# A change to a kernel

A Trainium2 kernel in raw Bass. Each change is traced through the code before it is run; then its result is given, and at the end why.

## The inputs

From the reference program:

~~~python
D_MODEL = 1024
BATCH = 1
SEQ = 1024
DEPTH = 2
DEC_BATCH = 8
DEC_SEQ = 8
PAST_LEN = 1024
PAGE_SIZE = 128
N_A_LAYERS = DEPTH // 2
N_B_LAYERS = DEPTH - N_A_LAYERS
D_CONV = D_MODEL
CONV_W = 3
N_HEADS = 16
HEAD_DIM = 64
D_ATT = N_HEADS * HEAD_DIM
D_PLE = 256
Q_BLOCK = 128
EPS = 1e-6
NEG_INF = -1e30
kernel_name = "yoco_shortconv_forgetting_attention_step"
_drawn_inputs = setup_inputs
def setup_inputs(seed: int = 0) -> dict:
    key = jax.random.key(seed)
    ks = jax.random.split(key, 24)
    f32 = jnp.float32
    n_pages = PAST_LEN // PAGE_SIZE
    n_pool = (5 * DEC_BATCH * n_pages) // 4
    nrm = lambda k, shape, s: jax.random.normal(k, shape, f32) * s
    x_prompt = nrm(ks[0], (BATCH, SEQ, D_MODEL), 1.0)
    x_sample = nrm(ks[1], (DEC_BATCH, DEC_SEQ, D_MODEL), 1.0)
    p_prompt = nrm(ks[2], (DEPTH, BATCH, SEQ, D_PLE), 1.0)
    p_sample = nrm(ks[3], (DEPTH, DEC_BATCH, DEC_SEQ, D_PLE), 1.0)
    state_conv = nrm(ks[4], (N_A_LAYERS, DEC_BATCH, CONV_W - 1, D_CONV), 1.0)
    cache_k = nrm(ks[5], (n_pool, PAGE_SIZE, N_HEADS, HEAD_DIM), 1.0)
    cache_v = nrm(ks[6], (n_pool, PAGE_SIZE, N_HEADS, HEAD_DIM), 1.0)
    head_bias = 2.0 + 4.0 * jax.random.uniform(ks[7], (N_HEADS,), f32)
    cache_logf = jax.nn.log_sigmoid(head_bias + nrm(ks[8], (n_pool, PAGE_SIZE, N_HEADS), 1.0))
    page_table = jax.random.permutation(ks[9], n_pool)[:DEC_BATCH * n_pages].reshape(
        DEC_BATCH, n_pages).astype(jnp.int32)
    norm_a = 1.0 + nrm(ks[10], (N_A_LAYERS, D_MODEL), 0.02)
    w_in_a = nrm(ks[11], (N_A_LAYERS, D_MODEL, 4 * D_CONV), D_MODEL ** -0.5)
    conv_w_a = nrm(ks[12], (N_A_LAYERS, CONV_W, D_CONV), CONV_W ** -0.5)
    w_out_a = nrm(ks[13], (N_A_LAYERS, D_CONV, D_MODEL), 0.5 * D_CONV ** -0.5)
    norm_kv = 1.0 + nrm(ks[14], (D_MODEL,), 0.02)
    w_kv = nrm(ks[15], (D_MODEL, 2 * D_ATT + N_HEADS), D_MODEL ** -0.5)
    b_f = 2.0 + 4.0 * jax.random.uniform(ks[16], (N_HEADS,), f32)
    norm_b = 1.0 + nrm(ks[17], (N_B_LAYERS, D_MODEL), 0.02)
    w_in_b = nrm(ks[18], (N_B_LAYERS, D_MODEL, 2 * D_ATT), D_MODEL ** -0.5)
    w_out_b = nrm(ks[19], (N_B_LAYERS, D_ATT, D_MODEL), 0.5 * D_ATT ** -0.5)
    w_ple_proj = nrm(ks[20], (DEPTH, D_PLE, D_MODEL), 0.5 * D_PLE ** -0.5)
    w_ple_gate = nrm(ks[21], (DEPTH, D_MODEL, D_MODEL), D_MODEL ** -0.5)
    norm_f = 1.0 + nrm(ks[22], (D_MODEL,), 0.02)
    return {
        "x_prompt": x_prompt, "x_sample": x_sample, "p_prompt": p_prompt, "p_sample": p_sample,
        "state_conv": state_conv, "cache_k": cache_k, "cache_v": cache_v, "cache_logf": cache_logf,
        "page_table": page_table,
        "norm_a": norm_a, "w_in_a": w_in_a, "conv_w_a": conv_w_a, "w_out_a": w_out_a,
        "norm_kv": norm_kv, "w_kv": w_kv, "b_f": b_f,
        "norm_b": norm_b, "w_in_b": w_in_b, "w_out_b": w_out_b,
        "w_ple_proj": w_ple_proj, "w_ple_gate": w_ple_gate, "norm_f": norm_f,
    }
def setup_inputs(seed=0):
    import zlib
    import numpy as np
    out = dict(_drawn_inputs(seed))
    spreads = {}
    factors = {'norm_kv': 2.871, 'norm_b': 8.0, 'norm_f': 2.824}
    for name, (base, spread) in spreads.items():
        noise = np.random.default_rng([zlib.crc32(name.encode()), seed]).standard_normal(out[name].shape)
        drawn = base * np.exp(spread * noise) if base else spread * noise
        out[name] = __import__('jax').numpy.asarray(drawn.astype(out[name].dtype))
    for name, factor in factors.items():
        out[name] = (out[name] * factor).astype(out[name].dtype)
    return out
~~~

## The kernel

This version passes the check below. Parts that the changes do not touch are left out, as marked.

~~~python
from contextlib import ExitStack
import numpy as np
import concourse.bass as bass
from concourse import mybir
F32 = mybir.dt.float32
F32R = mybir.dt.float32r
BF16 = mybir.dt.bfloat16
I32 = mybir.dt.int32
ALU = mybir.AluOpType
ACT = mybir.ActivationFunctionType
AXX = mybir.AxisListType.X
P = 128
D = 1024
KC = D // P
SEQ, DB, DS = 1024, 8, 8
NS = DB * DS
TT = SEQ + NS
PLE, PC = 256, 2
H, HD = 16, 64
NPAIR = H // 2
# ... lines 21 to 24 left out
SCALE = HD ** -0.5
# ... lines 26 to 30 left out
G_A, G_KV, G_B, G_F, G_CW, G_ST, G_N = 0, 1, 2, 3, 4, 7, 24
N_A1, N_A2, N_A3, N_F, N_B1, N_B2, N_B3, N_END = 0, 32, 40, 48, 49, 81, 89, 97
# ... lines 33 to 35 left out
B_B2 = B_B1 + 96
# ... lines 37 to 47 left out
PIECES = 48
assert sum(x[1] for x in STEPS if x[0] == "D") == PIECES
P_OFF = [sum((x + 1) * P for x in range(qb)) for qb in range(2 * QG + 1)]
# ... lines 51 to 57 stand in the diff
}
START = {name: n for per in LEAD.values() for name, n in per.items()}
def f(x):
    return x.bitcast(F32)
def program(nc, a, o, d):
    es = ExitStack()
    with es:
        def sb(ctx, name, shape, dt=F32):
            return ctx.enter_context(nc.sbuf_tensor(name, shape, dt))
        def sem(name):
            return es.enter_context(nc.semaphore(name))
        raw = sb(es, "w_raw", [P, 2, KC + PC, P])
        whi = sb(es, "w_hi", [P, 2, KC + PC, P], F32R)
        wlo = sb(es, "w_lo", [P, 2, KC + PC, P], F32R)
        ident = sb(es, "ident", [P, P])
        ones = sb(es, "ones", [P, P])
        tri = sb(es, "tri", [P, P])
        identb = sb(es, "identb", [P, P], BF16)
        maskb = sb(es, "maskb", [P, P], BF16)
        same = sb(es, "same", [NS, NS])
        maskQ = sb(es, "maskQ", [NS, NS], BF16)
# ... lines 79 to 84 stand in the diff
        sl.close()
        qd = sb(es, "qd", [P, NPAIR, DB, 2 * DS])
        knT = sb(es, "knT", [P, NPAIR, NS])
        zsS = sb(es, "zsS", [P, NPAIR, NS])
        vnew = sb(es, "vnew", [NS, D])
        lfn = sb(es, "lfn", [P, 9, H])
        cn = sb(es, "cn", [NS, H])
        sh = ExitStack()
# ... lines 93 to 119 stand in the diff
        QA = sb(s1, "QA", [P, 2, SEQ], F32R)
        QB = sb(s1, "QB", [HD + AUG, 2, SEQ], F32R)
        VS = sb(s1, "VS", [P, PAGES, 2, P], F32R)
# ... lines 123 to 127 left out
        zf = sb(s1, "zf", [P, TT])
        yT = sb(s1, "yT", [P, TT])
# ... lines 130 to 157 left out
        Osb = sb(s2, "Osb", [P, 2, P])
        s2.close()
# ... lines 160 to 176 stand in the diff
        sems = {k: sem(k) for k in names}
        def loaded(n0, per=2, i=0):
            return 32 * (n0 // 2 + 1) + 16 * per * i
        block = es.enter_context(nc.Block())
# ... lines 181 to 183 left out
        w_kv, w_in_b, w_out_b = wv(a["w_kv"]), wv(a["w_in_b"][0]), wv(a["w_out_b"][0])
# ... lines 185 to 194 left out
        o_yp = o["y_prompt"][0].rearrange("(t p) c -> p t c", p=P)
        o_ys = o["y_sample"].rearrange("b t c -> (b t) c")
# ... lines 197 to 203 left out
        def at_pair(t, j):
            return t[:, bass.ds(j, 1)]
        @block.sync
        def _(sp):
# ... lines 208 to 210 left out
            for src, r, n in ((a["norm_a"][0:1, :], G_A, 1), (row(a["norm_kv"]), G_KV, 1),
# ... lines 212 to 214 left out
                sp.dma_start(sZ[r:r + n, 0:D], src).then_inc(sems["in_rows"], 16)
            sp.dma_start(Y[:, 4:8, 0:D], x_p[:, 4:8, :]).then_inc(sems["in_x1"], 16)
            sp.dma_start(sA[0:NS, 0:D], x_s).then_inc(sems["in_x2"], 16)
# ... lines 218 to 224 left out
            def load(n, par, src, proj=None, cols=P):
                sp.wait_ge(sems["w_split"], START["w_split"] + n - 1)
                sp.sem_inc(sems["sp_step"], 1)
                if proj is None:
                    for c in (0, 4):
                        sp.dma_start(raw[:, par, c:c + 4, 0:cols], src[:, c:c + 4, :]).then_inc(sems[f"w_in{par}"], 16)
# ... lines 231 to 238 stand in the diff
                for dst, src in ((sA[:, 0:D], p_p[r][:, 0:4, :]), (sZ[:, 0:D], p_p[r][:, 4:8, :])):
                    sp.dma_start(dst.rearrange("p (t c) -> p t c", c=PLE), src).then_inc(sems[f"ple{r}_in"], 16)
                sp.dma_start(sU[0:NS, 0:PLE], p_s[r]).then_inc(sems[f"ple{r}_in"], 16)
# ... lines 242 to 245 left out
            with sp.Fori(0, KC) as j:
                for t in range(4):
                    load(4 * j + t, t % 2, w_in_a[:, :, bass.ds(A1_COLS[t] + P * j, P)])
                    with nc.allow_non_contiguous_dma(reason="16 log forget values per row"):
                        for pg in (2 * t, 2 * t + 1):
                            sp.dma_start(at_pair(LFP[:, pg], j).rearrange("p b h -> p (b h)"), cl[page(j, pg), :]).then_inc(sems["s_logf"], 16)
            load_out(N_A2, w_out_a)
# ... lines 253 to 260 stand in the diff
            for k in range(KC):
                sp.dma_start(d["x"][k], X[:, k, :]).then_inc(sems["x_parked"], 16)
            load(N_B1, N_B1 % 2, w_kv[:, :, 0:P])
# ... lines 264 to 279 left out
                sp.wait_ge(sems["kv_nat"], 6 * j + 3 * t + 3)
                sp.sem_inc(sems["sp_step"], 1)
                o_p, o_s = o_kv[t]
                sp.dma_start(o_p[:, :, bass.ds(P * j, P)], KN[:, 0:8, :]).then_inc(sems["kv_out"], 16)
                sp.dma_start(o_s[:, bass.ds(P * j, P)], KN[0:NS, 8, :]).then_inc(sems["kv_out"], 16)
# ... lines 285 to 295 left out
            def half1(j, more):
# ... lines 297 to 301 left out
                sp.wait_ge(sems["o_done"], START["o_done"] + 4 * j + 4)
                sp.sem_inc(sems["sp_step"], 1)
                sp.dma_start(d["y"][bass.ds(j, 1)].rearrange("a p n -> (a p) n"), yT[:, 0:SEQ]).then_inc(sems["y_out"], 16)
# ... lines 305 to 317 left out
            half1(NPAIR - 1, False)
            sp.wait_ge(sems["y_out"], START["y_out"] + 16 * NPAIR)
            sp.wait_ge(sems["kv_out"], START["kv_out"] + 64 * NPAIR)
# ... lines 321 to 326 stand in the diff
                    if pg == 0:
                        sp.wait_ge(sems["s_pv"], START["s_pv"] + b)
# ... lines 329 to 335 left out
                    sp.sem_inc(sems["sp_step"], 1)
                    sp.dma_start(Kr[:, pg, :], ck[rows, :]).then_inc(sems[f"k_in{pg}"], 16)
# ... lines 338 to 355 stand in the diff
        def _(g):
            g.memset(ones[:, :], 1.0)
            g.memset(ident[:, :], 0.0)
# ... lines 359 to 382 left out
            g.drain().then_inc(sems["const_ready"], 1)
            def gain(par, r, count, done=None):
# ... lines 385 to 412 left out
            for t in range(1, 4):
                gain_b1(0, t)
# ... lines 415 to 420 stand in the diff
                pe.sem_inc(sems[k], n)
            mm, tp = pe.matmul, pe.transpose
            def tile(n, par, bank, free, hr=None, k0=0, nk=KC, hi=Hhi, lo=Hlo):
                pe.wait_ge(sems["w_split"], START["w_split"] + n + 1)
# ... lines 425 to 435 left out
            pe.wait_ge(sems["const_ready"], 1)
# ... lines 437 to 440 left out
            for k in range(KC):
                for h_ in range(2):
                    if k == 0:
                        pe.wait_ge(sems[f"in_x{h_}"], 16)
                    else:
                        pe.wait_ge(sems[("x_act", "x_dve")[h_]], (k, 2 * k - 1)[h_])
                    for i in range(4):
                        last = tp(PS[:, h_, i * P:(i + 1) * P], Y[:, 4 * h_ + i, k * P:(k + 1) * P], ident[:, :])
                    last.then_inc(sems["x_turned"], 1)
# ... lines 450 to 456 stand in the diff
            with pe.Fori(0, KC) as j:
                for t in range(4):
                    free = [lambda b: pe.wait_ge(sems["dve_evac"], START["dve_evac"] + 6 * j - 3 + b + 1), lambda b: pe.wait_ge(sems["act_evac"], 6 * j + b + 1),
                            lambda b: pe.wait_ge(sems["dve_evac"], START["dve_evac"] + 6 * j + b + 1), lambda b: pe.wait_ge(sems["act_evac"], 6 * j + 3 + b + 1)][t]
                    tile(4 * j + t, t % 2, 0, free, hr=0)
            def out_tiles(n0, ed0, hr):
                with pe.Fori(0, KC // 2) as i:
                    for u in range(2):
                        tile(n0 + 2 * i + u, (n0 + u) % 2, 0,
                             lambda b: pe.wait_ge(sems["dve_evac"], START["dve_evac"] + ed0 + 6 * i + 3 * u - 3 + b + 1), hr=hr)
            def feed(r, n0, ea0, ed0, hr):
# ... lines 468 to 479 left out
                pe.wait_ge(sems["dve_evac"], START["dve_evac"] + ed0)
                with pe.Fori(0, KC // 2) as i:
                    for u in range(2):
                        n, par = n0 + 2 * i + u, (n0 + u) % 2
                        tile(n, par, 0, lambda b: pe.wait_ge(sems["act_evac"], ea0 + 6 * i + 3 * u - 3 + b + 1), hr=hr)
                        tile(n, par, 3, lambda b: pe.wait_ge(sems["dve_evac"], START["dve_evac"] + ed0 + 6 * i + 3 * u - 3 + b + 1),
                             k0=KC, nk=PC, hi=PTh, lo=PTl)
# ... lines 487 to 509 left out
            def dense_piece(j, half, p):
                i, b, k = 2 * half + p // 24, p % 24 // KC, p % KC
                g_ = 4 * j + 3 + i
                par = (N_B1 + 3 + i) % 2
                if p % 24 == 0:
                    pe.wait_ge(sems["w_split"], START["w_split"] + N_B1 + g_ + 1)
# ... lines 516 to 527 left out
                    pe.wait_ge(sems["staged"], 3 * j + (1, 3)[t])
                if i == 2:
                    pe.wait_ge(sems["kv_nat"], 6 * j + 3 * t + 1)
# ... lines 531 to 534 left out
                last.then_inc(sems["kv_turned"], 1)
# ... lines 536 to 540 left out
                    pe.wait_ge(sems["kq_lo"], 3 * j + 2 + hh)
# ... lines 542 to 555 left out
                    pe.wait_ge(sems["kv_nat"], 6 * j + 6 + 3 * hh)
                pe.wait_ge(sems["p_lo"], START["p_lo"] + 24 * j + u - 1)
# ... lines 558 to 566 left out
                    pe.wait_ge(sems["o_done"], START["o_done"] + 4 * j + 2 * hh + grp)
                    pe.wait_ge(sems["v_lo"], j + 1)
                pe.wait_ge(sems["p_lo"], START["p_lo"] + 24 * j + u + 1)
# ... lines 570 to 603 left out
            pe.wait_ge(sems["p_lo"], START["p_lo"] + 24 * NPAIR)
            pe.wait_ge(sems["o_done"], START["o_done"] + 4 * NPAIR)
# ... lines 606 to 630 left out
                pe.wait_ge(sems["s_osb"], START["s_osb"] + b)
# ... lines 632 to 654 left out
                    pe.wait_ge(sems["s_pt1"], START["s_pt1"] + 2 * b + 1 + s_)
# ... lines 656 to 665 left out
                pe.wait_ge(sems["s_osb"], START["s_osb"] + b + 1)
# ... lines 667 to 673 left out
                pe.wait_ge(sems["s_pt1"], START["s_pt1"] + 2 * b)
# ... lines 675 to 696 left out
            with pe.Fori(0, DB - 1) as b:
                sample_batch(b, True)
# ... lines 699 to 715 stand in the diff
            for k, n in LEAD["scalar"].items():
                act.sem_inc(sems[k], n)
            af = act.activation
            def w_hi(par, blocks, count=None, gained=None, nk=KC):
                if gained is None:
                    act.wait_ge(sems[f"w_in{par}"], count)
                else:
# ... lines 723 to 738 stand in the diff
                    af(rs[:, s:e], PS[:, 3 + b, 0:e - s], ACT.Sqrt, scale=1.0 / D, bias=small[:, 31:32]).then_inc(sems[f"n{r}_rt"], 1)
# ... lines 740 to 753 stand in the diff
                for t in range(4):
                    act.drain()
# ... lines 756 to 759 left out
                    if t in (0, 2):
                        act.wait_ge(sems["dve_evac"], START["dve_evac"] + 6 * j)
                        for b, (s, e) in enumerate(BLK):
                            act.wait_ge(sems["block_done"], START["block_done"] + 12 * j + 3 * t + b + 1)
                            if t == 0:
                                af(sA[:, s:e], PS[:, b, 0:e - s], ACT.Copy).then_inc(sems["act_evac"], 1)
                            else:
                                af(sZ[:, s:e], PS[:, b, 0:e - s], ACT.Silu).then_inc(sems["act_evac"], 1)
            peeled(act, KC, conv_layer)
            act.wait_ge(sems["dve_evac"], START["dve_evac"] + ED_A2)
            act.wait_ge(sems["block_done"], START["block_done"] + B_A2)
            split_hi(Y)
            def out_tiles(n0, b0):
                def body(i, last):
                    for u in range(2):
                        n = n0 + u + 1
                        if last and u == 1:
                            w_hi(n % 2, b0 + 21, loaded(n, 2, 3), nk=KC + PC)
                        else:
                            w_hi(n % 2, b0 + 6 * i + 3 * u, loaded(n, 2, i))
                peeled(act, KC // 2, body)
            def feed(r, n0, b0, ed0, next_hi):
                for g_ in range(6):
# ... lines 783 to 785 left out
                    af(PTh[:, c, h_ * 512:h_ * 512 + n], PS[:, 3 + h_, 0:n], ACT.Copy).then_inc(sems[f"ple{r}_hi"], 1)
                act.wait_ge(sems["dve_evac"], START["dve_evac"] + ed0)
                act.wait_ge(sems["block_done"], START["block_done"] + b0)
                split_hi(X)
                def body(i, last):
                    for u in range(2):
# ... lines 792 to 794 left out
                        else:
                            w_hi((n0 + u + 1) % 2, b0 + 12 * i + 6 * u, loaded(n0 + u + 1, 2, i), nk=KC + PC)
                        act.wait_ge(sems["x_sum"], START["x_sum"] + 8 * r + 2 * i + u - 1)
# ... lines 798 to 813 stand in the diff
            act.wait_ge(sems["x_parked"], 16 * KC)
            for b, (s, e) in enumerate(BLK):
                act.wait_ge(sems["block_done"], START["block_done"] + B_F + b + 1)
                af(fl[:, s:e], PS[0:H, b, 0:e - s], ACT.Identity, bias=bf_col[:, 0:1]).then_inc(sems["act_evac"], 1)
# ... lines 818 to 821 left out
            af(fm[:, :], fe[:, :], ACT.Ln, bias=1.0).then_inc(sems["f_ln"], 1)
# ... lines 823 to 827 left out
            def exp_scores(j, hh, qb):
                n = (qb + 1) * P
                act.wait_ge(sems["rowmax"], 16 * j + 8 * hh + qb + 1)
                af(Pb[:, P_OFF[qb]:P_OFF[qb + 1]], score_bank(qb)[:, 0:n], ACT.Exp, bias=small[:, qb:qb + 1],
                   accum_out=small[:, 8 + qb:9 + qb]).then_inc(sems["exp"], 1)
            def p_hi(j, hh, grp, kb):
# ... lines 834 to 836 left out
                act.wait_ge(sems["pv"], START["pv"] + 24 * j + u - 1)
                af(pTh[:, kb % 2, q0 * P:512], PS[:, 5 + kb % 2, q0 * P:512], ACT.Copy).then_inc(sems["p_hi"], 1)
# ... lines 839 to 845 stand in the diff
                for half in range(2):
                    af(KA[64 * half:64 * half + 64, hh, :], stK[64 * hh:64 * hh + 64, 0:SEQ], ACT.Copy)
# ... lines 848 to 851 left out
            def evacuate(j, half, i, b, attend):
                g_ = 4 * j + 3 + i
                s, e = BLK[b]
                if i == 0 and b == 0:
                    act.wait_ge(sems["o_done"], START["o_done"] + 4 * j)
                if i == 1 and b == 0 and attend:
                    act.wait_ge(sems["kq_lo"], 3 * j + 3)
                if i == 2 and b == 0 and attend:
                    act.wait_ge(sems["kv_turned"], 6 * j + 6)
                if i == 3 and b == 0:
                    act.wait_ge(sems["kq_lo"], 3 * j + 6)
                act.wait_ge(sems["block_done"], START["block_done"] + B_B1 + 3 * g_ + b + 1)
                af((zf, stK, stQ, stQ)[i][:, s:e], PS[:, b, 0:e - s], ACT.Copy,
                   scale=SCALE if i == 2 else 1.0).then_inc(sems["act_evac"], 1)
                if b < NB - 1:
# ... lines 867 to 874 stand in the diff
                    q_hi(0)
                    act.drain().then_inc(sems["kq_hi"], 1)
            leaves = [{7: (0, 0), 15: (0, 1), 23: (0, 2), 31: (1, 0), 39: (1, 1), 47: (1, 2)},
                      {7: (2, 0), 15: (2, 1), 23: (2, 2), 37: (3, 0), 39: (3, 1), 47: (3, 2)}]
            def beside(j, half, p, attend, more):
# ... lines 880 to 882 left out
                if half == 0 and p == 4 and attend:
                    act.wait_ge(sems["kv_nat"], 6 * j + 6)
                    act.wait_ge(sems["pv"], START["pv"] + 24 * j)
                    af(VS[:, :, :, 0:HD], KN[:, 0:8, :].rearrange("p t (h n) -> p t h n", h=2), ACT.Copy).then_inc(sems["v_hi"], 1)
                if half == 1 and p == 0 and more:
                    k_hi(0)
                    act.drain().then_inc(sems["kq_hi"], 1)
# ... lines 890 to 895 left out
                    act.drain().then_inc(sems["kq_hi"], 1)
# ... lines 897 to 926 left out
            def sample_batch(b, more):
# ... lines 928 to 940 left out
                for r in (0, 2, 4):
                    bank, s_, k0 = P_ROUNDS[r]
                    act.wait_ge(sems["s_back"], 5 * b + r + 1)
                    if k0 == PAGES:
                        af(PsT[0:NS, :, 8, :], PS[0:NS, bank, 0:2 * P].rearrange("p (s n) -> p s n", s=2), ACT.Copy).then_inc(sems["s_pt0"], 1)
                    else:
                        af(PsT[:, s_, k0:k0 + 4, :].rearrange("p t n -> p (t n)"), PS[:, bank, :], ACT.Copy).then_inc(sems["s_pt0"], 1)
                if more:
# ... lines 949 to 974 stand in the diff
                ve.sem_inc(sems[k], n)
            tt_, ts_, stt = ve.tensor_tensor, ve.tensor_scalar, ve.scalar_tensor_tensor
# ... lines 977 to 982 stand in the diff
                ve.wait_ge(sems["x_turned"], 3 * k + 2)
# ... lines 984 to 995 stand in the diff
                ve.drain()
            def h_lo(src, k, h0):
                ve.wait_ge(sems["h_hi"], h0 + k + 1)
                tt_(Hlo[:, k, :], src, f(Hhi[:, k, :]), ALU.subtract).then_inc(sems["h_ready"], 1)
            def normed(r, gain, h0):
                reciprocals(r)
                for k in range(KC + 1):
# ... lines 1003 to 1019 stand in the diff
                        w_lo(N_A2 % 2, N_A2)
                    else:
                        w_lo((t + 1) % 2, 4 * j + t + 1)
                    ve.drain()
                    if t == 1:
                        for b, (s, e) in enumerate(BLK):
# ... lines 1026 to 1032 left out
                            ins.then_inc(sems["dve_evac"], 1)
# ... lines 1034 to 1051 left out
                    if t == 3:
                        for b, (s, e) in enumerate(BLK):
                            ve.wait_ge(sems["block_done"], START["block_done"] + 12 * j + 9 + b + 1)
                            tt_(at_pair(Y, j).rearrange("p a n -> p (a n)")[:, s:e], PS[:, b, 0:e - s], sC[:, s:e],
                                ALU.mult).then_inc(sems["dve_evac"], 1)
            peeled(ve, KC, conv_layer)
            def split_lo(src, h0):
                for k in range(KC):
                    h_lo(src[:, k, :], k, h0)
# ... lines 1061 to 1071 stand in the diff
                peeled(ve, KC // 2, body)
            def feed(r, n0, b0, ea0, h0):
                for g_ in range(6):
                    ve.wait_ge(sems[f"ple{r}_hi"], g_ + 1)
                    c, h_ = divmod(g_, 3)
                    n = 512 if h_ < 2 else NS
# ... lines 1078 to 1083 stand in the diff
                        if last and u == 1:
                            if r == 0:
                                w_lo(n % 2, N_F)
                        else:
                            w_lo(n % 2, n + 2 * i, nk=KC + PC)
                        for b, (s, e) in enumerate(BLK):
                            ve.wait_ge(sems["act_evac"], ea0 + 6 * i + 3 * u + b + 1)
                            ve.wait_ge(sems["block_done"], START["block_done"] + b0 + 12 * i + 6 * u + 3 + b + 1)
# ... lines 1092 to 1104 stand in the diff
            ve.memset(one16[:, :], 1.0)
            ve.wait_ge(sems["f_ln"], 1)
            stt(out=lfT[:, :], in0=fl[:, :], scalar=0.0, in1=fm[:, :], op0=ALU.min, op1=ALU.subtract)
# ... lines 1108 to 1118 left out
            ve.tensor_copy(lf8[:, :, :], lfn[0:NS, 8, :].unsqueeze(1).to_broadcast([NS, DB, H])).then_inc(sems["s_lf8"], 1)
# ... lines 1120 to 1135 left out
            def p_lo(j, hh, grp, kb):
# ... lines 1137 to 1140 left out
                    ALU.subtract).then_inc(sems["p_lo"], 1)
# ... lines 1142 to 1146 left out
                tt_(yT[hs, cols], yT[hs, cols], zf[hs, cols], ALU.mult).then_inc(sems["o_done"], 1)
            def keep_part(j, t, i):
                if i == 0:
                    ve.wait_ge(sems["kv_out"], START["kv_out"] + 64 * j + 32 * t)
                    if t == 0:
                        ve.wait_ge(sems["v_hi"], j)
                ve.wait_ge(sems["kv_turned"], 6 * j + 3 * t + i + 1)
                if i < 2:
                    x, n = TURN_PARTS[i][0], len(TURN_PARTS[i])
                    ve.tensor_copy(KN[:, x:x + n, :].rearrange("p t n -> p (t n)"), PS[:, 5 + i, 0:n * P]).then_inc(sems["kv_nat"], 1)
# ... lines 1157 to 1161 left out
                    ve.drain().then_inc(sems["kv_nat"], 1)
# ... lines 1163 to 1174 left out
            def beside(j, half, p, attend, more):
# ... lines 1176 to 1178 left out
                if half == 0 and p == 6 and attend:
                    ve.wait_ge(sems["v_hi"], j + 1)
                    tt_(VS[:, :, :, HD:], KN[:, 0:8, :].rearrange("p t (h n) -> p t h n", h=2),
                        f(VS[:, :, :, 0:HD]), ALU.subtract).then_inc(sems["v_lo"], 1)
                if half == 1 and p == 2 and more:
                    ve.wait_ge(sems["kq_hi"], 3 * j + 4)
                    k_lo(0)
                    ve.tensor_copy(at_pair(knT, j + 1).rearrange("p a n -> p (a n)"), stK[:, SEQ:])
                    ve.drain().then_inc(sems["kq_lo"], 1)
                if half == 1 and p == 27 and more:
                    ve.wait_ge(sems["kq_hi"], 3 * j + 5)
                    q_lo(0)
                    q_sample(j + 1, 0)
                    ve.drain().then_inc(sems["kq_lo"], 1)
                if half == 1 and p == 34 and more:
                    ve.wait_ge(sems["kq_hi"], 3 * j + 6)
                    k_lo(1)
                    q_lo(1)
# ... lines 1197 to 1209 stand in the diff
                for step in STEPS:
                    if step[0] == "S":
# ... lines 1212 to 1241 left out
            ve.wait_ge(sems["y_out"], START["y_out"] + 16 * NPAIR)
            ve.wait_ge(sems["kv_out"], START["kv_out"] + 64 * NPAIR)
# ... lines 1244 to 1247 left out
                               PS[:, 1, :].rearrange("p (i n) -> p i n", i=4)).then_inc(sems["s_kt1"], 1)
# ... lines 1249 to 1263 left out
            def sample_batch(b, more):
# ... lines 1265 to 1283 left out
                    ve.tensor_copy(PsT[:, s_, k0:k0 + 4, :].rearrange("p t n -> p (t n)"), PS[:, bank, :]).then_inc(sems["s_pt1"], 1)
# ... lines 1285 to 1290 left out
                ve.drain().then_inc(sems["s_osb"], 1)
# ... lines 1292 to 1303 left out
            ve.tensor_copy(onesr[:, :], ones[0:NS, 0:1].to_broadcast([NS, 512]))
            ve.drain()
# ... lines 1306 to 1336 stand in the diff
OUTS = [("y_prompt", (1, SEQ, D)), ("y_sample", (DB, DS, D)), ("conv_prompt", (1, 1, CW - 1, D)),
        ("k_prompt", (1, SEQ, H, HD)), ("v_prompt", (1, SEQ, H, HD)), ("logf_prompt", (1, SEQ, H)),
        ("conv_sample", (1, DB, CW - 1, D)), ("k_sample", (DB, DS, H, HD)), ("v_sample", (DB, DS, H, HD)),
# ... lines 1340 to 1359 left out
~~~

## The check

Each version is built for the chip and then run in the instruction-level simulator with its race detector on. The run must end, and the outputs must be finite and agree with the reference within bounds. A version can fail by a data race, a semaphore race, a deadlock, NaN or inf, wrong values, a read of memory that it has not written, or a refusal by the build. The simulator fills memory that was never written with NaN and refuses most reads of bytes that still belong to an earlier tile. The race detector takes semaphore waits and drains, with what follows from them, as order. Queue order serves between TensorE's matmuls and transposes, except in the row-tile case below; on another engine it does not order a compute instruction's write after an earlier compute instruction's read, whatever the distance. It also counts as data races, when nothing orders them, two engines on one PSUM bank and 32-partition quadrant, reads included; two matmuls from different row tiles of one tiling mode into one bank and quadrant; and two Pool instructions in which different Q7 cores both read or both write the same 16 partitions, the cores being counted from each operand's start partition. A wait on an engine's compute instruction covers its earlier compute instructions. Most reads of SBUF or PSUM bytes last written under another tensor's name are refused, padding included.

## Change 1, to the kernel above

~~~diff
--- before.py
+++ after.py
@@ -51,7 +51,7 @@
 P_ROUNDS = [(2, 0, 0), (3, 0, 4), (4, 0, PAGES), (5, 1, 0), (7, 1, 4)]
 LEAD = {
     "tensor": {"block_done": 6, "score": 1, "turned": 1, "pv": 1, "s_score": 2, "s_pv": 1},
-    "vector": {"w_split": 2, "x_sum": 2, "dve_evac": 6, "o_done": 1, "p_lo": 1, "s_kt1": 1, "s_pt1": 1, "s_osb": 1,
+    "vector": {"n0_acc": 2, "n1_acc": 2, "n2_acc": 2, "w_split": 2, "x_sum": 2, "dve_evac": 6, "o_done": 1, "p_lo": 1, "s_kt1": 1, "s_pt1": 1, "s_osb": 1,
                "s_out": 1},
     "scalar": {"exp": 1, "s_kt0": 1, "s_exp": 1, "s_pt0": 1},
     "sync": {"kv_out": 16, "y_out": 16},
@@ -79,6 +79,7 @@
         GT = sb(es, "GT", [P, KC, G_N])
         bf_col = sb(es, "bf_col", [H, 1])
         pt = sb(es, "pt", [1, DB * PAGES], I32)
+        rt = sb(es, "rt", [P, 9])
         small = sb(es, "small", [P, 32])
         sl = ExitStack()
         LFP = sb(sl, "LFP", [P, PAGES, DB, H])
@@ -93,27 +94,25 @@
         Hhi = sb(sh, "Hhi", [P, KC, TT], F32R)
         Hlo = sb(sh, "Hlo", [P, KC, TT], F32R)
         sa = ExitStack()
-        X = sb(sa, "X", [P, KC, TT])
-        Y = sb(sa, "Y", [P, KC, TT])
         sA = sb(sa, "scrA", [P, TT])
         sU = sb(sa, "scrU", [P, 2 + SEQ + DB * (DS + 2)])
         sC = sb(sa, "scrC", [P, TT])
         sZ = sb(sa, "scrZ", [P, TT])
         uc = sb(sa, "uc", [P, KC, 18])
-        sa.close()
-        Up = sU[:, 0:2 + SEQ]
-        Us = sU[:, 2 + SEQ:].rearrange("p (b t) -> p b t", b=DB)
-        ss, sq = sC, [sA, sZ]
-        rs = sC
+        X = sb(sa, "X", [P, KC, TT])
+        sy = ExitStack()
+        Y = sb(sy, "Y", [P, KC, TT])
+        sy.close()
         sp_ = ExitStack()
-        Xp = sb(sp_, "X_again", [P, KC, TT])
         PTh = sb(sp_, "PTh", [P, PC, TT], F32R)
         PTl = sb(sp_, "PTl", [P, PC, TT], F32R)
         sg = sb(sp_, "sg", [P, 2, TT])
         sp_.close()
-        pn = sA
-        pn2 = sZ
-        pnS = sU
+        sa.close()
+        Up = sU[:, 0:2 + SEQ]
+        Us = sU[:, 2 + SEQ:].rearrange("p (b t) -> p b t", b=DB)
+        ss, rs = sC, sC
+        sq = [[sU[:, 0:TT], sZ[:, :]], [sA[:, :], sZ[:, :]], [sA[:, :], sZ[:, :]]]
         s1 = ExitStack()
         KA = sb(s1, "KA", [P, 2, SEQ], F32R)
         KB = sb(s1, "KB", [HD + AUG, 2, SEQ], F32R)
@@ -160,17 +159,20 @@
         PS = es.enter_context(nc.psum_tensor("PS", [P, 8, 512], F32))
         flat = PS[:, :, :].rearrange("p b n -> p (b n)")
         S = flat[:, 3 * 512:6 * 512]
+        uc_rows = Y[0:18, 6, 0:D]
+        def y_rows(tt):
+            return Y[:, tt, 0:D] if tt < 8 else sU[0:NS, 0:D]
         def score_bank(qb):
             return PS[:, 3 + qb % 2, :] if qb < 4 else S
         names = (
             "const_ready sp_step in_rows in_x0 in_x1 in_x2 w_in0 w_in1 w_gained w_hi w_split block_done act_evac dve_evac "
             "h_hi h_ready g_turned g_ready x_turned x_act x_dve x_sum x_parked x_back y_back y_merged out_dma "
             "uc_turned uc_act uc_out f_raw f_abs f_exp f_ln f_lf f_turned f_nat f_aug f_augdma "
-            "staged kv_turned kv_nat kv_out kq_hi kq_lo v_hi v_lo z_exp z_done y_used "
+            "staged kv_turned kv_nat kv_out kq_hi kq_lo v_hi v_lo z_done "
             "score rowmax exp rinv p_begun p_norm turned p_hi p_lo pv o_up o_done y_out "
             "s_table s_logf s_rest s_lf8 s_cn s_cnsb s_restsb s_restout s_restin qd_zero s_prep s_kturn s_kt0 s_kt1 s_score "
             "s_all s_max s_exp s_back s_pt0 s_pt1 s_pv s_osb s_yturn s_out aug_in0 aug_in1 "
-                        "y_norm y_turned y_act y_dve y_dma0 y_dma1").split()
+                        "y_norm y_turned y_act y_dve y_dma y_sq y_root y_inv").split()
         names += [f"{k}{i}" for i in range(PAGES) for k in ("k_in", "v_in")]
         names += [f"n{r}_{k}" for r in range(3) for k in ("sq", "acc", "ps", "rt", "tmp")]
         names += [f"ple{r}_{k}" for r in range(2) for k in ("in", "turned", "hi", "lo")]
@@ -231,8 +233,8 @@
                 else:
                     sp.dma_start(raw[:, par, 0:KC, :], src).then_inc(sems[f"w_in{par}"], 16)
                     sp.dma_start(raw[:, par, KC:, :], proj).then_inc(sems[f"w_in{par}"], 16)
-            def load_out(n0, w):
-                with sp.Fori(0, KC // 2) as i:
+            def load_out(n0, w, first=0):
+                with sp.Fori(first, KC // 2) as i:
                     for u in range(2):
                         load(n0 + 2 * i + u, (n0 + u) % 2, w[:, :, bass.ds(2 * P * i + P * u, P)])
             def load_feed(n0, r):
@@ -253,8 +255,8 @@
             sp.wait_ge(sems["dve_evac"], START["dve_evac"] + ED_A2)
             load_feed(N_A3, 0)
             sp.wait_ge(sems["uc_act"], 2)
-            sp.dma_start(o["conv_prompt"][0, 0], sC[0:2, 0:D]).then_inc(sems["uc_out"], 16)
-            sp.dma_start(o["conv_sample"][0].rearrange("b w c -> (b w) c"), sC[2:18, 0:D]).then_inc(sems["uc_out"], 16)
+            sp.dma_start(o["conv_prompt"][0, 0], uc_rows[0:2, :]).then_inc(sems["uc_out"], 16)
+            sp.dma_start(o["conv_sample"][0].rearrange("b w c -> (b w) c"), uc_rows[2:18, :]).then_inc(sems["uc_out"], 16)
             with nc.allow_non_contiguous_dma(reason="the last 16 columns of w_kv"):
                 load(N_F, N_F % 2, w_kv[:, :, 2 * D:2 * D + H], cols=H)
             sp.wait_ge(sems["x_sum"], START["x_sum"] + 8)
@@ -321,6 +323,11 @@
             sp.dma_start(f(RT[:, :, :]), d["rest"]).then_inc(sems["s_restin"], 16)
             for pg in range(PAGES):
                 sp.dma_start(Kr[:, pg, :], ck[page(0, pg), :]).then_inc(sems[f"k_in{pg}"], 16)
+            for u in range(2):
+                load(N_B2 + u, (N_B2 + u) % 2, w_out_b[:, :, P * u:P * u + P])
+            sp.wait_ge(sems["o_done"], START["o_done"] + 4 * NPAIR)
+            for k in range(KC):
+                sp.dma_start(Y[:, k, 0:SEQ], d["y"][k]).then_inc(sems["y_back"], 16)
             def value_pages(b):
                 for pg in range(PAGES):
                     rows = page(b, pg)
@@ -338,18 +345,14 @@
             value_pages(DB - 1)
             sp.wait_ge(sems["s_out"], START["s_out"] + DB)
             for k in range(KC):
-                sp.dma_start(Y[:, k, 0:SEQ], d["y"][k]).then_inc(sems["y_back"], 16)
-            for k in range(KC):
                 sp.dma_start(X[:, k, :], d["x"][k]).then_inc(sems["x_back"], 16)
-            load_out(N_B2, w_out_b)
+            load_out(N_B2, w_out_b, 1)
             load_feed(N_B3, 1)
             for tt in range(9):
-                n = P if tt < 8 else NS
                 sp.wait_ge(sems["y_act"], tt + 1)
                 sp.wait_ge(sems["y_dve"], tt + 1)
-                sp.dma_start(o_yp[:, tt, :] if tt < 8 else o_ys, Y[0:n, tt % 2, 0:D]).then_inc(sems[f"y_dma{tt % 2}"], 16)
-            sp.wait_ge(sems["y_dma0"], 80)
-            sp.wait_ge(sems["y_dma1"], 64)
+                sp.dma_start(o_yp[:, tt, :] if tt < 8 else o_ys, y_rows(tt)).then_inc(sems["y_dma"], 16)
+            sp.wait_ge(sems["y_dma"], 16 * 9)
             sp.wait_ge(sems["out_dma"], 32)
             sp.wait_ge(sems["uc_out"], 32)
         @block.gpsimd
@@ -415,6 +418,9 @@
             with g.Fori(0, NPAIR - 1) as j:
                 iteration(j, True)
             iteration(NPAIR - 1, False)
+            for k in range(KC):
+                g.wait_ge(sems["n2_sq"], k + 1)
+                g.tensor_scalar(X[:, k, :], X[:, k, :], GT[:, k, G_F:G_F + 1], 1.0, ALU.mult, ALU.mult).then_inc(sems["y_norm"], 1)
         @block.tensor
         def _(pe):
             for k, n in LEAD["tensor"].items():
@@ -450,7 +456,7 @@
                 pe.wait_ge(sems["in_x2"], 16) if k == 0 else pe.wait_ge(sems["x_dve"], 2 * k)
                 tp(PS[:, 2, 0:NS], sA[0:NS, k * P:(k + 1) * P], ident[0:NS, 0:NS]).then_inc(sems["x_turned"], 1)
             def norm_sum(r):
-                pe.wait_ge(sems[f"n{r}_acc"], KC - 1)
+                pe.wait_ge(sems[f"n{r}_acc"], START[f"n{r}_acc"] + KC)
                 for b, (s, e) in enumerate(BLK):
                     mm(PS[:, 3 + b, 0:e - s], ones[:, :], ss[:, s:e], start=True, stop=True).then_inc(sems[f"n{r}_ps"], 1)
             norm_sum(0)
@@ -699,17 +705,21 @@
             sample_batch(DB - 1, False)
             out_tiles(N_B2, ED_B2, 32)
             feed(1, N_B3, EA_B3, ED_B3, 40)
-            norm_sum(2)
-            pe.wait_ge(sems["y_norm"], KC)
             pe.wait_ge(sems["dve_evac"], START["dve_evac"] + ED_END)
             pe.wait_ge(sems["act_evac"], EA_END)
+            pe.wait_ge(sems["n2_acc"], START["n2_acc"] + KC)
+            for tt in range(9):
+                n = P if tt < 8 else NS
+                last = mm(PS[0:n, 7, tt:tt + 1], ss[:, tt * P:tt * P + n], ones[:, 0:1], start=True, stop=True)
+            last.then_inc(sems["y_sq"], 1)
+            pe.wait_ge(sems["y_norm"], KC)
             for tt in range(9):
                 n = P if tt < 8 else NS
                 for c in range(2):
-                    if tt:
-                        pe.wait_ge(sems[("y_act", "y_dve")[c]], tt)
+                    if tt >= 2:
+                        pe.wait_ge(sems[("y_act", "y_dve")[c]], tt - 1)
                     for i in range(4):
-                        last = tp(PS[0:n, c, i * P:(i + 1) * P], X[:, 4 * c + i, tt * P:tt * P + n], ident[:, :])
+                        last = tp(PS[0:n, 2 * (tt % 2) + c, i * P:(i + 1) * P], X[:, 4 * c + i, tt * P:tt * P + n], ident[:, :])
                     last.then_inc(sems["y_turned"], 1)
         @block.scalar
         def _(act):
@@ -723,16 +733,19 @@
                     act.wait_ge(sems["w_gained"], gained)
                 act.wait_ge(sems["block_done"], START["block_done"] + blocks)
                 af(whi[:, par, 0:nk, :], raw[:, par, 0:nk, :], ACT.Copy).then_inc(sems["w_hi"], 1)
-            for k in range(KC):
-                act.wait_ge(sems["x_turned"], 3 * k + 1)
-                af(X[:, k, 0:512], PS[:, 0, :], ACT.Copy).then_inc(sems["x_act"], 1)
+            def square(r, k, par):
+                act.wait_ge(sems[f"n{r}_acc"], START[f"n{r}_acc"] + k - 1)
+                af(sq[r][par], at_pair(X, k).rearrange("p a n -> p (a n)"), ACT.Square).then_inc(sems[f"n{r}_sq"], 1)
+            act.wait_ge(sems["const_ready"], 1)
+            for k in range(KC + 1):
+                if k < KC:
+                    act.wait_ge(sems["x_turned"], 3 * k + 1)
+                    af(X[:, k, 0:512], PS[:, 0, :], ACT.Copy).then_inc(sems["x_act"], 1)
+                    act.drain()
+                if k:
+                    act.wait_ge(sems["x_dve"], 2 * k)
+                    square(0, k - 1, (k - 1) % 2)
             w_hi(0, -3, loaded(0))
-            def squares(r, x_ok):
-                for k in range(KC):
-                    x_ok(k)
-                    if k >= 3:
-                        act.wait_ge(sems[f"n{r}_acc"], k - 2)
-                    af(ss[:, :] if k == 0 else sq[k % 2][:, :], X[:, k, :], ACT.Square).then_inc(sems[f"n{r}_sq"], 1)
             def roots(r):
                 for b, (s, e) in enumerate(BLK):
                     act.wait_ge(sems[f"n{r}_ps"], b + 1)
@@ -740,14 +753,10 @@
             def normed_hi(r):
                 for k in range(KC):
                     act.wait_ge(sems[f"n{r}_tmp"], k + 1)
-                    af(Hhi[:, k, :], sq[k % 2][:, :], ACT.Copy).then_inc(sems["h_hi"], 1)
+                    af(Hhi[:, k, :], sq[r][k % 2], ACT.Copy).then_inc(sems["h_hi"], 1)
             def split_hi(src):
                 for k in range(KC):
                     af(Hhi[:, k, :], src[:, k, :], ACT.Copy).then_inc(sems["h_hi"], 1)
-            act.wait_ge(sems["const_ready"], 1)
-            act.wait_ge(sems["x_turned"], 3 * KC)
-            act.drain()
-            squares(0, lambda k: act.wait_ge(sems["x_dve"], 2 * k + 2))
             roots(0)
             normed_hi(0)
             def conv_layer(j, last):
@@ -798,16 +807,16 @@
                         for b, (s, e) in enumerate(BLK):
                             act.wait_ge(sems["block_done"], START["block_done"] + b0 + 12 * i + 6 * u + b + 1)
                             af(sg[:, u, s:e], PS[:, b, 0:e - s], ACT.Sigmoid).then_inc(sems["act_evac"], 1)
+                        act.wait_ge(sems["x_sum"], START["x_sum"] + 8 * r + 2 * i + u + 1)
+                        square(r + 1, 2 * i + u, u)
                 peeled(act, KC // 2, body)
             out_tiles(N_A2, B_A2)
             for c in range(2):
                 act.wait_ge(sems["uc_turned"], c + 1)
-                af(sC[0:18, c * 512:(c + 1) * 512], PS[0:18, 6 + c, :], ACT.Copy).then_inc(sems["uc_act"], 1)
+                af(uc_rows[:, c * 512:(c + 1) * 512], PS[0:18, 6 + c, :], ACT.Copy).then_inc(sems["uc_act"], 1)
             act.drain()
             feed(0, N_A3, B_A3, ED_A3, lambda blocks: w_hi(N_F % 2, blocks, gained=1))
             act.drain()
-            act.wait_ge(sems["uc_out"], 32)
-            squares(1, lambda k: act.wait_ge(sems["x_sum"], START["x_sum"] + k + 1))
             roots(1)
             act.wait_ge(sems["block_done"], START["block_done"] + B_F)
             normed_hi(1)
@@ -839,7 +848,7 @@
             def o_up(j, hh, grp):
                 act.wait_ge(sems["pv"], START["pv"] + 24 * j + 12 * hh + (4, 12)[grp])
                 if hh == 0 and grp == 0:
-                    act.wait_ge(sems["z_done"], j + 1)
+                    act.wait_ge(sems["y_out"], START["y_out"] + 16 * j)
                 hs = slice(64 * hh, 64 * hh + 64)
                 af(yT[hs, 512 * grp:512 * grp + 512], PS[64:128, 7, :], ACT.Copy).then_inc(sems["o_up"], 1)
             def k_hi(hh):
@@ -867,8 +876,7 @@
                     return
                 if i == 0:
                     act.drain()
-                    act.wait_ge(sems["y_out"], START["y_out"] + 16 * j)
-                    af(yT[:, :], zf[:, :], ACT.Exp, scale=-1.0).then_inc(sems["z_exp"], 1)
+                    af(zf[:, :], zf[:, :], ACT.Silu).then_inc(sems["z_done"], 1)
                 else:
                     act.drain().then_inc(sems["staged"], 1)
                 if i == 2:
@@ -949,26 +957,25 @@
                     keep_keys(b + 1, 2)
             for pg in range(3):
                 keep_keys(0, pg)
+            w_hi(N_B2 % 2, B_B2 - 3, loaded(N_B2))
             with act.Fori(0, DB - 1) as b:
                 sample_batch(b, True)
             sample_batch(DB - 1, False)
             act.drain()
             act.wait_ge(sems["y_back"], 16 * KC)
             act.wait_ge(sems["y_merged"], 1)
-            w_hi(N_B2 % 2, B_B2 - 3, loaded(N_B2))
             split_hi(Y)
             out_tiles(N_B2, B_B2)
             feed(1, N_B3, B_B3, ED_B3, None)
             act.drain()
-            squares(2, lambda k: act.wait_ge(sems["x_sum"], START["x_sum"] + 8 + k + 1))
-            roots(2)
-            act.drain()
+            act.wait_ge(sems["y_sq"], 1)
+            for n, c in ((P, slice(0, 8)), (NS, slice(8, 9))):
+                af(rt[0:n, c], PS[0:n, 7, c], ACT.Sqrt, scale=1.0 / D, bias=small[0:n, 31:32]).then_inc(sems["y_root"], 1)
+            act.wait_ge(sems["y_inv"], 1)
             for tt in range(9):
                 n = P if tt < 8 else NS
                 act.wait_ge(sems["y_turned"], 2 * tt + 1)
-                if tt >= 2:
-                    act.wait_ge(sems[f"y_dma{tt % 2}"], 16 * (tt // 2))
-                af(Y[0:n, tt % 2, 0:512], PS[0:n, 0, :], ACT.Copy).then_inc(sems["y_act"], 1)
+                af(y_rows(tt)[:, 0:512], PS[0:n, 2 * (tt % 2), :], ACT.Copy, scale=rt[0:n, tt:tt + 1]).then_inc(sems["y_act"], 1)
         @block.vector
         def _(ve):
             for k, n in LEAD["vector"].items():
@@ -977,6 +984,11 @@
             def w_lo(par, n, nk=KC):
                 ve.wait_ge(sems["w_hi"], n + 1)
                 tt_(wlo[:, par, 0:nk, :], raw[:, par, 0:nk, :], f(whi[:, par, 0:nk, :]), ALU.subtract).then_inc(sems["w_split"], 1)
+            def add_square(r, k, par):
+                ve.wait_ge(sems[f"n{r}_sq"], k + 1)
+                tt_(ss[:, :], ss[:, :], sq[r][par], ALU.add)
+                ve.drain().then_inc(sems[f"n{r}_acc"], 1)
+            ve.memset(ss[:, :], 0.0)
             ve.wait_ge(sems["g_turned"], 1)
             ve.tensor_copy(GT[:, :, :].rearrange("p k n -> p (k n)"), PS[:, 7, 0:KC * G_N]).then_inc(sems["g_ready"], 1)
             for k in range(KC):
@@ -984,12 +996,10 @@
                 ve.tensor_copy(X[:, k, 512:SEQ], PS[:, 1, :]).then_inc(sems["x_dve"], 1)
                 ve.wait_ge(sems["x_turned"], 3 * k + 3)
                 ve.tensor_copy(X[:, k, SEQ:], PS[:, 2, 0:NS]).then_inc(sems["x_dve"], 1)
+                if k:
+                    add_square(0, k - 1, (k - 1) % 2)
+            add_square(0, KC - 1, 1)
             w_lo(0, 0)
-            def sum_squares(r):
-                for k in range(1, KC):
-                    ve.wait_ge(sems[f"n{r}_sq"], k + 1)
-                    tt_(ss[:, :], ss[:, :], sq[k % 2][:, :], ALU.add).then_inc(sems[f"n{r}_acc"], 1)
-                    ve.drain()
             def reciprocals(r):
                 ve.wait_ge(sems[f"n{r}_rt"], NB)
                 ve.reciprocal(rs[:, :], rs[:, :])
@@ -1003,17 +1013,16 @@
                     ve.drain()
                     if k < KC:
                         if gain is None:
-                            tt_(sq[k % 2][:, :], X[:, k, :], rs[:, :], ALU.mult).then_inc(sems[f"n{r}_tmp"], 1)
+                            tt_(sq[r][k % 2], X[:, k, :], rs[:, :], ALU.mult).then_inc(sems[f"n{r}_tmp"], 1)
                         else:
-                            stt(out=sq[k % 2][:, :], in0=X[:, k, :], scalar=GT[:, k, gain:gain + 1], in1=rs[:, :],
+                            stt(out=sq[r][k % 2], in0=X[:, k, :], scalar=GT[:, k, gain:gain + 1], in1=rs[:, :],
                                 op0=ALU.mult, op1=ALU.mult).then_inc(sems[f"n{r}_tmp"], 1)
                     if k:
                         ve.drain()
-                        h_lo(sq[(k - 1) % 2][:, :], k - 1, h0)
+                        h_lo(sq[r][(k - 1) % 2], k - 1, h0)
+            normed(0, G_A, 0)
             ve.memset(Up[:, 0:2], 0.0)
             ve.drain()
-            sum_squares(0)
-            normed(0, G_A, 0)
             def conv_layer(j, last):
                 for t in range(4):
                     if last and t == 3:
@@ -1061,11 +1070,13 @@
             def add_x(m, ps_, s, e):
                 x = at_pair(X, m).rearrange("p a n -> p (a n)")[:, s:e] if not isinstance(m, int) else X[:, m, s:e]
                 return tt_(x, x, ps_, ALU.add)
-            def out_tiles(n0, b0):
+            def out_tiles(n0, b0, x_back=False):
                 def body(i, last):
                     for u in range(2):
                         n = n0 + u + 1
                         w_lo(n % 2, n + 2 * i, nk=KC + PC if last and u == 1 else KC)
+                        if x_back:
+                            ve.wait_ge(sems["x_back"], 16 * KC)
                         for b, (s, e) in enumerate(BLK):
                             ve.wait_ge(sems["block_done"], START["block_done"] + b0 + 6 * i + 3 * u + b + 1)
                             add_x(2 * i + u, PS[:, b, 0:e - s], s, e).then_inc(sems["dve_evac"], 1)
@@ -1078,6 +1089,8 @@
                     tt_(PTl[:, c, h_ * 512:h_ * 512 + n], PS[:, 3 + h_, 0:n], f(PTh[:, c, h_ * 512:h_ * 512 + n]),
                         ALU.subtract).then_inc(sems[f"ple{r}_lo"], 1)
                 split_lo(X, h0)
+                ve.memset(ss[:, :], 0.0)
+                ve.drain()
                 def body(i, last):
                     for u in range(2):
                         n = n0 + u + 1
@@ -1092,13 +1105,13 @@
                             tt_(sg[:, u, s:e], sg[:, u, s:e], PS[:, 3 + b, 0:e - s], ALU.mult).then_inc(sems["dve_evac"], 1)
                         ve.drain()
                         add_x(2 * i + u, sg[:, u, :], 0, TT).then_inc(sems["x_sum"], 1)
+                        add_square(r + 1, 2 * i + u, u)
                 peeled(ve, KC // 2, body)
             split_lo(Y, 8)
             out_tiles(N_A2, B_A2)
             ve.drain()
             feed(0, N_A3, B_A3, EA_A3, 16)
             ve.drain()
-            sum_squares(1)
             normed(1, None, 24)
             ve.wait_ge(sems["f_raw"], 1)
             stt(out=fu[:, :], in0=fl[:, :], scalar=-1.0, in1=fl[:, :], op0=ALU.mult, op1=ALU.min).then_inc(sems["f_abs"], 1)
@@ -1197,13 +1210,7 @@
                     q_sample(j + 1, 1)
                     ve.drain().then_inc(sems["kq_lo"], 1)
                 if half == 0 and attend and p == 25:
-                    ve.wait_ge(sems["z_exp"], j + 1)
-                    ts_(yT[:, :], yT[:, :], 1.0, None, ALU.add)
-                    ve.drain()
-                    ve.reciprocal(yT[:, :], yT[:, :])
-                    ve.drain()
-                    tt_(zf[:, :], zf[:, :], yT[:, :], ALU.mult)
-                    ve.drain().then_inc(sems["z_done"], 1)
+                    ve.wait_ge(sems["z_done"], j + 1)
                     ve.tensor_copy(at_pair(zsS, j).rearrange("p a n -> p (a n)"), zf[:, SEQ:])
             def half_pair(j, half, more):
                 p = 0
@@ -1306,31 +1313,26 @@
             prepare(0)
             for pg in range(3):
                 keep_keys(0, pg)
+            w_lo(N_B2 % 2, N_B2)
             with ve.Fori(0, DB - 1) as b:
                 sample_batch(b, True)
             sample_batch(DB - 1, False)
             ve.drain()
             ve.tensor_copy(Y[:, :, SEQ:], zsS[:, :, :])
             ve.drain().then_inc(sems["y_merged"], 1)
-            w_lo(N_B2 % 2, N_B2)
             split_lo(Y, 32)
-            ve.wait_ge(sems["x_back"], 16 * KC)
-            out_tiles(N_B2, B_B2)
+            out_tiles(N_B2, B_B2, x_back=True)
             ve.drain()
             feed(1, N_B3, B_B3, EA_B3, 40)
             ve.drain()
-            sum_squares(2)
-            reciprocals(2)
-            ve.drain()
-            for k in range(KC):
-                stt(out=X[:, k, :], in0=X[:, k, :], scalar=GT[:, k, G_F:G_F + 1], in1=rs[:, :],
-                    op0=ALU.mult, op1=ALU.mult).then_inc(sems["y_norm"], 1)
+            ve.wait_ge(sems["y_root"], 2)
+            ve.reciprocal(rt[:, 0:8], rt[:, 0:8])
+            ve.reciprocal(rt[0:NS, 8:9], rt[0:NS, 8:9])
+            ve.drain().then_inc(sems["y_inv"], 1)
             for tt in range(9):
                 n = P if tt < 8 else NS
                 ve.wait_ge(sems["y_turned"], 2 * tt + 2)
-                if tt >= 2:
-                    ve.wait_ge(sems[f"y_dma{tt % 2}"], 16 * (tt // 2))
-                ve.tensor_copy(Y[0:n, tt % 2, 512:D], PS[0:n, 1, :]).then_inc(sems["y_dve"], 1)
+                ts_(y_rows(tt)[:, 512:D], PS[0:n, 2 * (tt % 2) + 1, :], rt[0:n, tt:tt + 1], None, ALU.mult).then_inc(sems["y_dve"], 1)
 INS = ["x_prompt", "x_sample", "p_prompt", "p_sample", "state_conv", "cache_k", "cache_v", "cache_logf",
        "page_table", "norm_a", "w_in_a", "conv_w_a", "w_out_a", "norm_kv", "w_kv", "b_f", "norm_b",
        "w_in_b", "w_out_b", "w_ple_proj", "w_ple_gate", "norm_f"]
~~~

### Trace

1. Hunks in order.
   - LEAD: `n0_acc`, `n1_acc`, `n2_acc` start at 2.
   - Buffers: `rt` [P, 9] added. `sA`, `sU`, `sC`, `sZ`, `uc` now precede `X`, then `Y`. `PTh`, `PTl`, `sg` lie over `Y`. `sq` becomes a table per norm.
   - Helpers and names: `uc_rows` in `Y[0:18, 6]`, `y_rows`; semaphores `y_dma`, `y_sq`, `y_root`, `y_inv`.
   - Sync: `load_out` gains `first`; conv rows leave from `uc_rows`; two B2 weight loads and the `y_back` loads move before the sample batches; the final stores use one semaphore.
   - Pool: eight in-place scalings of `X`.
   - PE: `norm_sum` counts to `KC`; final sums go into bank 7; output transposes use banks 0 to 3.
   - Scalar: `square` interleaved, `squares` removed with its `uc_out` wait, Silu on `zf`, early `w_hi(N_B2)`, final roots in `rt`.
   - Vector: `add_square`, memsets of `ss`, later `Up` memset, sigmoid-by-hand removed, early `w_lo`, `x_back` wait moved, final reciprocals.

2. Space. The `sa` total holds the same tensors, and the nested `sp_` (26112 bytes) fits inside `Y` (34816). Growth is `rt`, 36 bytes before any padding. No sum is needed.

3. Does `uc_rows` collide with `PTh`, `PTl` or `sg`? One slot of `Y` is 1088*4 = 4352 bytes, so slot 6 starts at 26112. `PTh` + `PTl` + `sg` = 3*8704 = 26112. The three end exactly where slot 6 begins, so feed 0 does not touch the rows.

4. First norm. Does the memset of `ss` reach the first add without a drain? `square(0, 0, 0)` follows `x_dve` >= 2, raised by Vector instructions after the memset, and Vector's add waits `n0_sq` >= 1. The order runs Vector to Scalar to Vector. For k = 0, `square` waits 2 - 1 = 1, met by the lead. For k = 2 it waits 3, so add 0 has released buffer 0. For k = 7 it waits 8, so six adds are done and add 5 has released buffer 1. PE waits 2 + 8 = 10, all adds.

5. Can that loop deadlock? At k, Scalar copies bank 0 and raises `x_act`, then waits `x_dve` >= 2k, which Vector gave in trip k-1. Vector's add k-1 waits a square that depends on that and, through `n0_acc`, on Vector's earlier adds. PE's next transposes depend on the copies. No cycle forms.

6. Is `sZ` free of the gain rows when square 1 writes it? Scalar's `x_dve` >= 4 follows Vector's wait on `g_turned`. `sU` is used in place of `sA`, which still holds the sample rows. The `Up` memset follows `normed(0)`: the last read of `sU` is `h_lo` for k = 6 in trip 7, and trip 8 begins with a drain.

7. Feed squares. `add_x` raises `x_sum`; `square` waits `START["x_sum"] + 8 * r + 2 * i + u + 1`, this very add (3 for r = 0, i = 0, u = 0; 18 at the end of r = 1). Vector then waits `n{r+1}_sq`. `sA` and `sZ` held the PLE rows, but Scalar has already evacuated all six `PTh` groups, so PE has read them. The memset of `ss` is followed by a drain.

8. Gate. `zf` becomes Silu in place after a Scalar drain, then `z_done`; Vector waits `z_done` >= j+1 before it copies `zsS`. `o_up` no longer needs `yT` cleared of the sigmoid scratch, and its wait on `y_out` >= 16 + 16j releases the previous store. The next `zf` write waits `o_done`.

9. Early B2 weights. For tile 81, parity 1, `loaded` gives 32*41, the 41 odd tiles up to 81. `B_B2 - 3` says tile 79 has left `whi`. The load of 83 waits for w_split 84, tile 81 split. Counts agree with `load_out(..., 1)`.

10. Output. Nine matmuls with `start=True` write single columns of bank 7; per the Trainium skill's PSUM page, `first_mm` clears bits, not data, and nothing accumulates, so columns survive. Scalar reads bank 7 after `y_sq`, while transposes use banks 0 to 3. At tt = 2 PE waits `y_act` and `y_dve` >= 1, which frees banks 0 and 1. `rt` is ordered by `y_root` 2, a drain and `y_inv`. Pool scales `X[:, k]` after `n2_sq` k+1, after the last reader of that slice, on SBUF operands only. Each `y_rows` slot is used once, so no store wait is needed.

11. Conv rows. The old scalar block held `act.wait_ge(sems["uc_out"], 32)` before `squares(1, ...)` rewrote `sC`. That wait is gone. Does anything now order the rows' stores before the next write of the same bytes? The stores read `uc_rows[0:2, :]` and `uc_rows[2:18, :]`, `Y` slot 6, partitions 0 to 17, columns 0 to 1023. The printed waits on `uc_out` reduce to one, at the very end of the sync block.

12. Who writes there before that? `sp.dma_start(Y[:, k, 0:SEQ], d["y"][k])` at k = 6 writes exactly those columns on all partitions, and comes long before the final `sp.wait_ge(sems["uc_out"], 32)`. The waits ahead of it are on `o_done`, `y_out`, `kv_out` and others, each on other DMAs or engines. Do later transfers on the same queue cover it, for instance `x_parked`? The Trainium skill's DMA page says completion is not FIFO per issuing engine. It does say earlier reads are finished when a later descriptor completes, but only within one queue of one SDMA engine; the 2-partition and 16-partition stores may use other engine sets than the later ones. Whether the detector accepts queue succession is not stated; the old kernel's split `y_dma0`/`y_dma1` points to single counts not being trusted. Attention or sample tensors over these bytes may meet the unwaited read even sooner, but those layouts are left out. In lines left out of the sync block a wait could stand; none is printed.

13. Early `Y` load against sample buffers. `Y` starts about 52.9 KB into `sa`; the sample buffers' layout is left out, so no overlap can be established. The attention readers finish by `o_done` and `y_out`.

14. Weighing. Counts, banks and values close everywhere else. The one open access is the `uc_out` read of `Y` slot 6 against the `y_back` write, after its only early wait was removed; it does not depend on schedule for a detector that wants a semaphore. The forecast is a data race, with the reservation that hidden lines or queue order may cover it.

Verdict before the run: it fails with a data race (chance of passing: 40 in 100).

### Result

The version passed the check.

## Why change 1 passed

A near version failed with a semaphore race:

~~~text
SemaphoreRace: DVE (I-8399) waits for semaphore $123 x_back >= 16, which can be met by SP (I-1281) (incremented it to 16) and also by SP (I-1288) (incremented it to 128): on hardware the wait may pass after either.
~~~

From that version to this one:

~~~diff
--- before.py
+++ after.py
@@ -1021,7 +1021,7 @@
                         ve.drain()
                         h_lo(sq[r][(k - 1) % 2], k - 1, h0)
+            normed(0, G_A, 0)
             ve.memset(Up[:, 0:2], 0.0)
             ve.drain()
-            normed(0, G_A, 0)
             def conv_layer(j, last):
                 for t in range(4):
@@ -1077,5 +1077,5 @@
                         w_lo(n % 2, n + 2 * i, nk=KC + PC if last and u == 1 else KC)
                         if x_back:
-                            ve.wait_ge(sems["x_back"], 32 * i + 16 * u + 16)
+                            ve.wait_ge(sems["x_back"], 16 * KC)
                         for b, (s, e) in enumerate(BLK):
                             ve.wait_ge(sems["block_done"], START["block_done"] + b0 + 6 * i + 3 * u + b + 1)
~~~

The near version broke at the reload of `X`. The sync queue issues eight `sp.dma_start(X[:, k, :], d["x"][k]).then_inc(sems["x_back"], 16)`, all on one semaphore, with no wait between them. The change moves Vector's wait inside `out_tiles`, ahead of each tile's `add_x`.

The passing version waits `ve.wait_ge(sems["x_back"], 16 * KC)`, that is 128. All eight transfers together raise exactly 128, so only the full set meets it and every slice of `X` has landed.

The near version waited `32 * i + 16 * u + 16`: 16 for the first tile, 32 for the second. Its message names that first wait, `x_back >= 16`, and two transfers that could meet it, I-1281 (count 16) and I-1288 (count 128). The fault is that a partial count does not say which slice has landed. The other hunk, which moves `normed(0, G_A, 0)` ahead of the `Up` memset, is not what the message reports: it keeps the norm's scratch in `sU` from overwriting the zeros.

The rule comes from the message and agrees with the Trainium skill's DMA page: the increments of transfers in flight on one semaphore mix, and completion is not FIFO per issuing engine. On a chip the near version's early wait could pass with slice 0 still stale (not run).

The trace in hindsight. Step 12 went wrong, and step 14 built its forecast of a data race on it; what step 11 states holds. Step 12 set aside queue succession because the conv stores "may use other engine sets than the later ones". The DMA page says HWDGE uses the lowest-numbered k engines, so stores on 2 or 16 engines likely lie within the 16 of a later 128-partition load. It also says that once a later descriptor completes, an earlier one in that queue of that engine has finished reading. `load(N_F, ...)` follows the stores on the sync queue, and its arrival is waited for before the `y_back` loads through `w_gained` (Pool's own wait on `w_in` is in lines left out), `w_hi` and `w_split`. The passing run reports no race there, without saying which order covers it; for a chip this rests on the page alone (not run).

Step 12 also read the old `y_dma0`/`y_dma1` split as distrust of single counts. A partial count fails where an increment it leaves out is ordered neither after the wait nor after the increments it counts; `y_dma` is waited only at its full 16 * 9.

Step 1 listed "`x_back` wait moved", yet no step tested it; `16 * KC` against eight increments of 16 would have closed it.

To carry over. When a wait on a semaphore shared by several DMAs in flight is moved or split, check that it asks for the full sum of their increments, or that each increment it leaves out is ordered after the wait or after the increments it counts. For a removed wait on a DMA that only reads, check whether a later, awaited DMA on the same queue and the same engines already shows that the read is over.
